# A change to a kernel

A Trainium2 kernel in Tile for eight cores. Each change is traced through the code before it is run; then its result is given, and at the end why.

## The inputs

From the reference program:

~~~python
D_MODEL = 1024
BATCH = 1
SEQ = 2048
DEPTH = 1
N_META = 16
D_MIX = D_MODEL
CONV_WIDTH = D_MIX // 4
HG_WIDTH = D_MIX // 2
HG_HEAD_DIM = 128
HG_HEADS = HG_WIDTH // HG_HEAD_DIM
POOL_WIDTH = D_MIX - CONV_WIDTH - HG_WIDTH
POOL_WINDOWS = (2, 4, 8, 16)
POOL_GROUPS = len(POOL_WINDOWS)
POOL_GROUP_DIM = POOL_WIDTH // POOL_GROUPS
SHORT_CONV_K = 3
FFN_CONV_K = 3
D_FF = 2816
CHUNK = 64
D_IN = 3 * CONV_WIDTH + 4 * HG_WIDTH + POOL_WIDTH
ALPHA = (2 * DEPTH) ** 0.25
BETA = (8 * DEPTH) ** -0.25
LN_EPS = 1e-5
RMS_EPS = 1e-6
F_FLOOR = 1e-30
SPLIT_SIZES = (CONV_WIDTH,) * 3 + (HG_WIDTH,) * 4 + (POOL_WIDTH,)
SPLIT_IDX = tuple(int(s) for s in np.cumsum(SPLIT_SIZES)[:-1])
kernel_name = "hymba_conv_hgrn2_pool_deepnorm"
_first_inputs = setup_float32
_narrow_inputs = setup_float32
~~~

The reference program's inputs, by name, type and shape, before any split over the cores:

~~~text
x: bfloat16 [1, 2048, 1024]
meta_tokens: bfloat16 [16, 1024]
hg_lower_bounds: bfloat16 [1, 512]
w_in: bfloat16 [1, 1024, 3072]
w_conv: bfloat16 [1, 256, 3]
w_pool: bfloat16 [1, 4, 64, 64]
pool_scale: bfloat16 [1, 256]
hg_norm_g: bfloat16 [1, 128]
w_o: bfloat16 [1, 1024, 1024]
ln1_g: bfloat16 [1, 1024]
ln1_b: bfloat16 [1, 1024]
w_up: bfloat16 [1, 1024, 5632]
w_ffn_conv: bfloat16 [1, 5632, 3]
b_ffn_conv: bfloat16 [1, 5632]
w_down: bfloat16 [1, 2816, 1024]
ln2_g: bfloat16 [1, 1024]
ln2_b: bfloat16 [1, 1024]
~~~

## The kernel

This version passes the check below. Parts that the changes do not touch are left out, as marked.

~~~python
import numpy as np
import ml_dtypes
import concourse.bass as bass
import concourse.tile as tile
from concourse import mybir
from concourse.libnrt import PhysicalAddress, get_dma_mask_from_physical, logical_to_physical_core_id
F32 = mybir.dt.float32
BF = mybir.dt.bfloat16
U8 = mybir.dt.uint8
ALU = mybir.AluOpType
ACTF = mybir.ActivationFunctionType
P = 128
HALO = 18
NT = 274
NY = 258
ALPHA = 2.0 ** 0.25
LN_EPS = 1e-5
RMS_EPS = 1e-6
F_FLOOR = 1e-30
WCOLS = 80
def input_shard_spec():
    return {}
def _core_table():
    t = np.zeros((8, P, WCOLS), np.float32)
    for c in range(8):
        for j in range(8):
            t[c, :, 16 + j] = 1.0 if j < c else 0.0
            t[c, :, 24 + j] = 0.0 if j < c else 1.0
        t[c, :64, 68] = 1.0 / 2
        t[c, 64:, 68] = 1.0 / 4
        t[c, :64, 69] = 1.0 / 8
        t[c, 64:, 69] = 1.0 / 15 if c == 0 else 1.0 / 16
        t[c, :64, 70] = 1.0 / 2
        t[c, 64:, 70] = 1.0 / 4
        t[c, :64, 71] = 1.0 / 8
        t[c, 64:, 71] = 1.0 / 16
        t[c, :, 72] = np.repeat([1, -1], 64)
        t[c, :, 73] = np.repeat([1, 1, -1, -1], 32)
        t[c, :, 74] = np.repeat([1, -1, 1, -1], 32)
        t[c, :, 75] = np.repeat([1, -1, -1, 1], 32)
    return t
def _masks():
    s = np.arange(P)[:, None]
    t = np.arange(P)[None, :]
    ms = [(s // 4 == t // 4) & (s <= t), (s // 16 == t // 16) & (s // 4 < t // 4), (s // 64 == t // 64) & (s // 16 < t // 16)]
    m = np.stack(ms, 1).astype(np.uint8)
    return np.repeat(m[:, :, None, :], 4, axis=2)
def _early_table():
    t = np.zeros((8, P, 34), np.float32)
    for c in range(8):
        if c:
            t[c, :HALO, :HALO] = np.eye(HALO)
            t[c, :, 18:34] = 8192.0
        else:
            t[c, HALO:HALO + 16, 2:18] = np.eye(16)
            t[c, :, 18:20] = 8192.0
    return t.astype(ml_dtypes.bfloat16)
def _rev(ap):
    dims = [list(d) for d in ap.ap]
    st, n = dims[-1]
    dims[-1] = [-st, n]
    return bass.AP(tensor=ap.tensor, offset=ap.offset + st * (n - 1), ap=dims)
def _address(logical, arm):
    return PhysicalAddress.from_phys(logical_to_physical_core_id(logical, arm.node_id_4), node_id=arm.node_id_4)
def _mask(src, dst, arm):
    return get_dma_mask_from_physical(logical_to_physical_core_id(src, arm.node_id_4), logical_to_physical_core_id(dst, arm.node_id_4))
def kernel(tc, ins, outs):
    nc = tc.nc
    out = outs[0]
    PSUM = bass.MemoryType.PSUM
    with (
        nc.allow_low_precision("bf16 compute"),
        tc.tile_pool(name="cst", bufs=1) as cst,
        tc.tile_pool(name="big", bufs=1) as big,
        tc.tile_pool(name="work", bufs=2) as work,
        tc.tile_pool(name="psum", bufs=8, space=PSUM) as psum,
    ):
        def ps(name):
            return psum.tile([P, 512], F32, tag="ps", name=name)
        core_d = nc.inline_tensor(_core_table(), name="core_table")
        mask_d = nc.inline_tensor(_masks(), name="mask_table")
        a32 = np.kron(np.ones((4, 4), np.float32), np.eye(32, dtype=np.float32))
        avg_d = nc.inline_tensor(np.stack([a32 / 4, a32 / 1024, a32 / -1024], 1), name="avg_table")
        early_d = nc.inline_tensor(_early_table(), name="early_table")
        ident_d = nc.inline_tensor(np.eye(P, dtype=np.float32).astype(ml_dtypes.bfloat16), name="ident_table")
        OFF_B, OFF_C, OFF_D = 49152, 98304, 114688
        x2 = ins["x"][0]
        ct = cst.tile([P, WCOLS], F32, name="ct")
        identt = cst.tile([P, P], BF, name="identt")
        onest = cst.tile([P, P], BF, name="onest")
        meant = cst.tile([P, P], BF, name="meant")
        aidentt = cst.tile([P, P], BF, name="aidentt")
        ident, ones, mean, aident = identt[:], onest[:], meant[:], aidentt[:]
        early = cst.tile([P, 34], BF, name="early")
        dg, hbig = early[0:HALO + 16, 0:18], early[:, 18:34]
        warm = cst.tile([P, P], BF, name="warm")
        nc.vector.memset(warm[:], 1.0)
        msk = cst.tile([P, 3, 512], U8, name="msk")
        xm = [big.tile([P, 1024], BF, offset=OFF_D + 2048 * i, name=f"xm{i}") for i in range(2)]
        xh = big.tile([HALO + 16, 1024], BF, offset=OFF_D + 4096, name="xh")
        w_in = ins["w_in"][0].rearrange("(k p) n -> p k n", p=P)
        cols = dict(f=(1280, 512), i=(1792, 512), q=(768, 512), g=(2304, 512),
                    p=(2816, 256), c=(0, 768))
        W = {}
        off = 0
        for nm, (c0, n) in cols.items():
            W[nm] = big.tile([P, 8, n], BF, offset=off, name=f"win_{nm}")
            off += 16 * n
        vecs = cst.tile([P, P], BF, name="vecs")
        fct = cst.tile([P, 384], BF, name="fct")
        nc.gpsimd.memset(vecs[:], 0.0)
        nc.gpsimd.memset(fct[:], 0.0)
        def load_w(nm, k0=0, k1=8, eng=nc.sync):
            c0, n = cols[nm]
            eng.dma_start(W[nm][:, k0:k1, :], w_in[:, k0:k1, c0:c0 + n])
        nc.gpsimd.dma_start(xh[HALO:HALO + 16, :], ins["meta_tokens"][:, :])
        nc.scalar.dma_start(identt[:], ident_d[:])
        load_w("f", 0, 1, nc.scalar)
        pid = nc.sync.partition_id()
        nc.sync.dma_start(xm[0][:], x2[bass.ds(pid * 256, 128), :])
        nc.sync.dma_start(xh[0:HALO, :], x2[bass.ds(((pid + 7) % 8) * 256 + 238, HALO), :])
        nc.sync.dma_start(xm[1][:], x2[bass.ds(pid * 256 + 128, 128), :])
        pid2 = nc.scalar.partition_id()
        nc.scalar.dma_start(early[:], early_d[bass.ds(pid2, 1)].rearrange("o p w -> p (o w)"))
        load_w("f", 1, 2, nc.scalar)
        load_w("f", 2, 4)
        load_w("f", 4, 6)
        load_w("f", 6, 8)
        for h in range(2):
            nc.sync.dma_start(W["q"][:, :, 256 * h:256 * h + 256], w_in[:, :, 768 + 256 * h:1024 + 256 * h])
        load_w("i")
        nc.sync.dma_start(ct[:], core_d[bass.ds(pid, 1)].rearrange("o p w -> p (o w)"))
        nc.sync.dma_start(msk[:], mask_d[:].rearrange("p l h t -> p l (h t)"))
        nc.sync.dma_start(vecs[0:44, :], ins["b_ffn_conv"][0].rearrange("(j p) -> j p", p=P))
        nc.sync.dma_start(vecs[44:52, :], ins["ln1_g"][0].rearrange("(j p) -> j p", p=P))
        nc.sync.dma_start(vecs[52:60, :], ins["ln1_b"][0].rearrange("(j p) -> j p", p=P))
        nc.sync.dma_start(vecs[60:62, :], ins["pool_scale"][0].rearrange("(j p) -> j p", p=P))
        nc.sync.dma_start(vecs[62:63, :], ins["hg_norm_g"][:, :])
        nc.sync.dma_start(fct[0:44, :], ins["w_ffn_conv"][0].rearrange("(j p) t -> j (p t)", p=P))
        nc.sync.dma_start(fct[44:46, :], ins["w_conv"][0].rearrange("(j p) t -> j (p t)", p=P))
        load_w("g")
        load_w("p")
        wpb = cst.tile([P, 2, P], BF, name="wpb")
        nc.gpsimd.memset(wpb[:], 0.0)
        for g in range(4):
            h = (g % 2) * 64
            nc.sync.dma_start(wpb[h:h + 64, g // 2, h:h + 64], ins["w_pool"][0, g])
        load_w("c")
        nc.vector.memset(onest[:], 1.0)
        nc.vector.memset(meant[:], 1.0 / 1024)
        nc.gpsimd.tensor_scalar(aident, ident, ALPHA, None, ALU.mult)
        zero = cst.tile([P, 1], F32, name="zero")
        nc.vector.memset(zero[:], 0.0)
        mhalf = cst.tile([P, 1], F32, name="mhalf")
        nc.vector.memset(mhalf[:], -0.5)
        epsr = cst.tile([P, 2], F32, name="epsr")
        nc.vector.memset(epsr[:, 0:1], RMS_EPS)
        nc.vector.memset(epsr[:, 1:2], LN_EPS)
        def region(start, end):
            at = [start]
            def alloc(name, shape, dtype):
                n = int(np.prod(shape[1:])) * mybir.dt.size(dtype)
                t = big.tile(shape, dtype, offset=at[0], name=name)
                at[0] += (n + 63) // 64 * 64
                assert at[0] <= end, (name, at[0] - end)
                return t
            return alloc
        E = mybir.EngineType
        dt = region(OFF_D + 8192, OFF_D + 61952)
        late = region(OFF_D, OFF_D + 8192)
        bt = region(OFF_B + 4 * 8192, OFF_C)
        NB = 288
        fg = bt("fg", [P, 4, NB], F32)
        R = bt("R", [P, 4, 272], F32)
# ... lines 175 to 177 left out
        KB = [[dt(f"K{i}", [P, 4, NB], BF) for i in range(4)]]
# ... lines 179 to 201 left out
        for lev, u in ((0, 1), (1, 4)):
            for j in (1, 2):
                v = KB[lev][j][:].rearrange("p h (n b) -> p (h n) b", b=4 * u)
                nc.gpsimd.memset(v[:, :, (j + 1) * u:4 * u], 0.0)
        nosync = mybir.DependencyInfo(mybir.DependencyClass.NoSync, mybir.DependencyReason.DATA)
        def table_set(name, after):
            t = nc.scalar.preload_act_table_set(name)
            for a in after:
                tc.add_manual_dep(t.ins, a.ins.name, nosync, reason="table set follows the last user of the one before")
            return t
        def behind(inst, t):
            tc.add_manual_dep(inst.ins, t.ins.name, nosync, reason="uses the table set")
            return inst
        tw = ps("warm")
        def warmup(n):
            for _ in range(n):
                nc.tensor.matmul(tw[:].rearrange("p (a b) -> p a b", a=4), warm[:], warm[:].unsqueeze(1).to_broadcast([P, 4, P]), start=True, stop=True)
        xT = cst.tile([P, 8, NT], BF, name="xT")
        def xm_tr(T):
            c0 = HALO + T * P
            for k0, n in ((0, 2), (2, 2), (4, 4)):
                pt = psum.tile([P, n, P], BF, tag="ps", name="pt")
                for k in range(n):
                    nc.tensor.transpose(pt[:, k, :], xm[T][:, (k0 + k) * P:(k0 + k + 1) * P], ident)
                (nc.vector.tensor_copy if k0 < 4 else nc.scalar.copy)(xT[:, k0:k0 + n, c0:c0 + P], pt[:])
        nc.scalar.preload_act_table_set("sigmoid_and_others")
        with tc.manual_schedule(engines={E.PE}):
# ... lines 229 to 232 left out
            for k in range(8):
                nc.tensor.matmul(phv[:, k, :], xh[:, k * P:(k + 1) * P], dg, start=True, stop=True)
            nc.vector.tensor_copy(xT[:, :, 0:HALO], phv)
            xm_tr(1)
            warmup(1)
        A = [late("A0", [P, 4, NT], BF), late("A1", [P, 4, P + HALO], BF), late("A2", [P, 4, 32], BF)]
        for a in A:
            nc.gpsimd.memset(a[:], 0.0)
        def inproj(w, m, c0=0):
            t = ps("pin")
            for k in range(8):
                nc.tensor.matmul(t[:, c0:NT], W[w][:, k, m * P:(m + 1) * P], xT[:, k, c0:NT], start=(k == 0), stop=(k == 7))
            return t
        K0 = KB[0][0]
        sigs = []
        tf = [ps(f"pf{h}") for h in range(4)]
        for k0, k1 in ((0, 1), (1, 2), (2, 4), (4, 6), (6, 8)):
            for h in range(4):
                for k in range(k0, k1):
                    nc.tensor.matmul(tf[h][:, 0:NT], W["f"][:, k, h * P:(h + 1) * P], xT[:, k, :], start=(k == 0), stop=(k == 7))
                    if k == 0:
                        nc.tensor.matmul(tf[h][:, 0:16], ones, hbig, start=False, stop=False, skip_group_check=True)
        for h in range(4):
            sigs.append(nc.scalar.activation(fg[:, h, 0:NT], tf[h][:, 0:NT], ACTF.Sigmoid))
            sigs.append(nc.scalar.activation(K0[:, h, 0:NT], tf[h][:, 0:NT], ACTF.Sigmoid, scale=-1.0))
            nc.vector.tensor_scalar(fg[:, h, 0:NT], fg[:, h, 0:NT], F_FLOOR, None, ALU.max)
            nc.vector.tensor_tensor_scan(_rev(R[:, h, 0:271]), _rev(fg[:, h, 1:272]), zero[:].to_broadcast([P, 271]), 1.0, ALU.mult, ALU.add)
            nc.vector.tensor_mul(kd[:, h, 0:272], K0[:, h, 0:272], R[:, h, :])
        dseg = ssend[:, 512:520].bitcast(F32)
# ... lines 262 to 271 left out
        def itok_mm(c):
            t = ps("pi")
            for k in range(8):
                nc.tensor.matmul(t[:], xT[:, k, 128 * c:128 * c + 128], W["i"][:, k, :], start=(k == 0), stop=(k == 7))
            nc.scalar.copy(itok[c][:], t[:])
        def kd_tr(c):
            t = psum.tile([P, 4, P], BF, tag="ps", name="ptk")
            for h in range(4):
                nc.tensor.transpose(t[:, h, :], kd[:, h, C0[c]:C0[c] + 128], ident)
            nc.scalar.copy(kdT[c][:], t[:])
# ... lines 282 to 284 left out
        ti = psum.tile([P, 4, P], BF, tag="ps", name="ti")
# ... lines 286 to 299 left out
        def ksteps(lev, u, nblk, dec):
            for j in (1, 2, 3):
                s = KB[lev][j - 1]
                d = KB[lev][j]
                if u < 16:
                    sv = s[:].rearrange("p h (n b) -> p (h n) b", b=4 * u)
                    dv = d[:].rearrange("p h (n b) -> p (h n) b", b=4 * u)
                    D_ = dec[:, :, j:j + 1].to_broadcast([P, nblk, j * u])
                    nc.vector.tensor_mul(dv[:, :, 0:j * u], sv[:, :, 0:j * u], D_)
                    nc.scalar.copy(dv[:, :, j * u:j * u + u], KB[lev][0][:].rearrange("p h (n b) -> p (h n) b", b=4 * u)[:, :, j * u:j * u + u])
                else:
                    sv = s[:, :, 0:256].rearrange("p h (n b) -> p h n b", b=4 * u)
                    dv = d[:, :, 0:256].rearrange("p h (n b) -> p h n b", b=4 * u)
                    D_ = dec[:, :, :, j:j + 1].to_broadcast([P, 4, 4, j * u])
                    nc.vector.tensor_mul(dv[:, :, :, 0:j * u], sv[:, :, :, 0:j * u], D_)
        def kcopy(lev, u, j):
            dv = KB[lev][j][:, :, 0:256].rearrange("p h (n b) -> p h n b", b=4 * u)
            sv = KB[lev][0][:, :, 0:256].rearrange("p h (n b) -> p h n b", b=4 * u)
            nc.gpsimd.tensor_copy(dv[:, :, :, j * u:j * u + u], sv[:, :, :, j * u:j * u + u])
# ... lines 319 to 331 left out
        nc.vector.tensor_mul(D128[:].unsqueeze(3), D64v[:, :, :, 0:1], D64v[:, :, :, 1:2])
        def evac(lev, c, t, b, t0):
            n = 128 if c < 2 else 32
            r = slice(128 - n, 128)
            def v(x):
                x = x[:, :, 0:n]
                return x[:, :, t0:n] if b >= n else x.rearrange("p h (m b) -> p h m b", b=b)[:, :, :, t0:b]
            m = msk[r, lev, :].rearrange("p (h t) -> p h t", h=4)[:, :, 128 - n:128]
            t = t[r, 0:4 * n].rearrange("p (h t) -> p h t", h=4)
            nc.vector.copy_predicated(v(A[c][r]), v(m), v(t))
        vt = cst.tile([P, 4, 64], F32, name="vt")
        gs = late("gs", [P, 4, NY], BF)
        silus = []
        def gate(h):
            t = inproj("g", h, 16)
            silus.append(behind(nc.scalar.activation(gs[:, h, :], t[:, 16:NT], ACTF.Silu), t_silu))
        def block4(c):
            n, k0 = (128 if c < 2 else 32), C0[c]
            t0 = k0 + 128 - n
            t = ps("pA")
            for h in range(4):
                for j in range(4):
                    nc.tensor.matmul(t[:, h * n + j:(h + 1) * n:4], KB[0][j][:, h, k0:k0 + 128], Q[:, h, t0 + j:t0 + n:4], start=True, stop=True)
            evac(0, c, t, 128, 0)
        with tc.manual_schedule(engines={E.PE}):
# ... lines 357 to 363 left out
            nc.scalar.copy(ssend[:, 0:512], tS[:])
        with tc.collective(replica_groups=[list(range(8))], shared_outs=[srecv[:]], sems=1) as cc:
            (sem,) = cc.sems
            inc = cc.remote_dma_broadcast_einops(srecv[:], ssend[:], remote_sem=sem, repeat="R p f -> S p R f")
            cc.wait_inc(sem, inc, acquire=[srecv[:]])
            trig = cc.last_trigger
        def later(inst):
            tc.add_manual_dep(inst.ins, trig.ins.name, mybir.DependencyInfo(mybir.DependencyClass.Sync, mybir.DependencyReason.DATA), reason="weights queue behind the exchange")
        wo = big.tile([P, 8, 1024], BF, offset=OFF_C, name="wo")
        later(nc.sync.dma_start(wo[:], ins["w_o"][0].rearrange("(k p) n -> p k n", p=P)))
        w_up = ins["w_up"][0].rearrange("(k p) (g n) -> p k g n", p=P, g=2)
        WU = {}
        def load_up(c, o):
            WU[c] = big.tile([P, 8, 2, 256], BF, offset=o, name=f"wup{c}")
            for g in range(2):
                later(nc.sync.dma_start(WU[c][:, :, g, :], w_up[:, :, g, 256 * c:256 * c + 256]))
        for c in range(4):
            load_up(c, OFF_B + 8192 * c)
        l2g = cst.tile([P, 512], BF, name="l2g")
        l2b = cst.tile([P, 512], BF, name="l2b")
        for h in range(2):
            later(nc.sync.dma_start(l2g[64 * h:64 * h + 64, :], ins["ln2_g"][0:1, 512 * h:512 * h + 512].to_broadcast([64, 512])))
            later(nc.sync.dma_start(l2b[64 * h:64 * h + 64, :], ins["ln2_b"][0:1, 512 * h:512 * h + 512].to_broadcast([64, 512])))
        avg = cst.tile([P, 3, P], F32, name="avg")
        later(nc.sync.dma_start(avg[:], avg_d[:]))
        l2gq = cst.tile([P, 256], BF, name="l2gq")
        l2bq = cst.tile([P, 256], BF, name="l2bq")
        for h in range(4):
            later(nc.sync.dma_start(l2gq[32 * h:32 * h + 32, :], ins["ln2_g"][0:1, 256 * h:256 * h + 256].to_broadcast([32, 256])))
            later(nc.sync.dma_start(l2bq[32 * h:32 * h + 32, :], ins["ln2_b"][0:1, 256 * h:256 * h + 256].to_broadcast([32, 256])))
        with tc.manual_schedule(engines={E.PE}):
            block4(1)
            block4(2)
            pv_ = psum.tile([P, 4, P], BF, tag="ps", name="pv_")
# ... lines 398 to 404 left out
        def fcw(jj, tp):
            return vt[:, 1 + tp, jj:jj + 1]
        def wcv(m, tp):
            return vt[:, 1 + tp, 44 + m:45 + m]
        Q4v = Q4[:].rearrange("p h (n b) -> p (h n) b", b=16)
        Q16v = Q16[:].rearrange("p h (n b) -> p (h n) b", b=16)
# ... lines 411 to 413 left out
        yT = big.tile([P, 8, NY], BF, offset=0, name="yT")
        QC = dt("QC", [P, 4, HALO], BF)
        QF = dt("QF", [P, 4, 256], BF)
        QCF = dt("QCF", [P, 4, HALO], BF)
# ... lines 418 to 428 left out
        with tc.manual_schedule(engines={E.PE, E.DVE, E.Pool, E.Activation}):
# ... lines 430 to 471 left out
            def diag(eng, h, j):
                w_ = wgt[:, h, j:j + 1]
                if eng == 0:
                    nc.vector.tensor_scalar(dgm[:, min(h, 2), j, :], ident, w_, None, ALU.mult)
                elif eng == 1:
                    nc.scalar.mul(dgm[:, min(h, 2), j, :], ident, w_)
                else:
                    nc.gpsimd.tensor_scalar(dgm[:, min(h, 2), j, :], ident, w_, None, ALU.mult)
            pvs = []
            def pool_in(m):
                t = inproj("p", m)
                v = bt2(f"pv{m}", [P, NT], F32)
                nc.scalar.copy(v[:], t[:, 0:NT])
                pvs.append(v)
# ... lines 486 to 491 left out
            for h in range(4):
                nc.tensor.matmul(t[:, h * 32 + 16:h * 32 + 32], KB[2][0][:, h, 160:288], Q16[:, h, 272:288], start=True, stop=True)
            evac(2, 2, t, 128, 16)
            for c in range(2):
                c0 = 128 * c
                t = ps("pA")
                for h in range(4):
                    for j in (1, 2, 3):
                        o_ = t[:, h * 128:(h + 1) * 128].rearrange("p (m b) -> p m b", b=64)[:, :, 16 * j:16 * j + 16]
                        r_ = Q16[:, h, c0:c0 + 128].rearrange("p (m b) -> p m b", b=64)[:, :, 16 * j:16 * j + 16]
                        nc.tensor.matmul(o_, KB[2][j - 1][:, h, c0:c0 + 128], r_, start=True, stop=True)
                evac(2, c, t, 64, 16)
            t = ps("pAx")
            tv = t[:].rearrange("p (c h t) -> p c h t", c=2, h=4)
            for c in range(2):
                for h in range(4):
                    nc.tensor.matmul(tv[:, c, h, :], K64[:, h, 128 * c:128 * c + 128], Q64[:, h, 128 * c + 64:128 * c + 128], start=True, stop=True)
            tx = tv
            t = ps("pAB")
            tab = t[:].rearrange("p (h t) -> p h t", h=4)
            for h in range(4):
                nc.tensor.matmul(tab[:, h, :], K128[:, h, 0:128], Q128[:, h, 128:256], start=True, stop=True)
            t = ps("pAC")
            tv = t[:, 0:8 * HALO].rearrange("p (c h t) -> p c h t", c=2, h=4)
            for h in range(4):
                nc.tensor.matmul(tv[:, 0, h, :], K128[:, h, 0:128], QC[:, h, :], start=True, stop=True)
                nc.tensor.matmul(tv[:, 1, h, :], K128[:, h, 128:256], Q64[:, h, 256:NT], start=True, stop=True)
            pool_in(1)
            nc.scalar.copy(A[0][:, :, 128:256], tab)
# ... lines 521 to 525 left out
            for m in range(2):
                v = pvs[m]
                s = work.tile([P, NT], F32, name="pl_s", tag="w", bufs=10)
                s2 = bt2("pl_s2", [P, NT], F32) if m == 0 else work.tile([P, NT], F32, name="pl_s2", tag="w", bufs=10)
# ... lines 530 to 534 left out
                else:
                    nc.gpsimd.tensor_add(s2[:, 3:NT], s[:, 3:NT], s[:, 1:NT - 2])
                    s8 = work.tile([P, NT], F32, name="pl_s8", tag="w", bufs=10)
# ... lines 538 to 542 left out
            def conv_a(m):
                tcc = inproj("c", 2 + m, 14)
                cc_s = work.tile([P, NT], F32, name="cc_s", tag="w", bufs=10)
                nc.scalar.copy(cc_s[:, 14:NT], tcc[:, 14:NT])
                return cc_s
            def conv_b(m, cc_s):
                tcv = inproj("c", 4 + m, 14)
                pr = work.tile([P, NT], F32, name="pr", tag="w", bufs=10)
                nc.vector.tensor_mul(pr[:, 14:NT], cc_s[:, 14:NT], tcv[:, 14:NT])
                cv = work.tile([P, NY], F32, name="cv", tag="w", bufs=10)
                nc.scalar.mul(cv[:], pr[:, 16:NT], wcv(m, 2))
                return pr, cv
            def conv_c(m, tp, pr, cv):
                nc.vector.scalar_tensor_tensor(cv[:], pr[:, 14 + tp:NT - 2 + tp], wcv(m, tp), cv[:], ALU.mult, ALU.add)
            def conv_d(m, cv):
                tcb = inproj("c", m, 16)
                nc.vector.tensor_mul(yT[:, m, :], cv[:], tcb[:, 16:NT])
# ... lines 560 to 563 left out
            pd = [work.tile([P, NY], BF, name="pl_d", tag="wb", bufs=5) for m in range(2)]
            def pool_d(m):
                fin, v, d = fins[m], pvs[m], pd[m]
                nc.vector.scalar_tensor_tensor(d[:], fin[:, 16:NT], ct[:, 70 + m:71 + m], v[:, 16:NT], ALU.mult, ALU.subtract)
            def pool_e(m):
                fin, v, d = fins[m], pvs[m], pd[m]
                nc.vector.scalar_tensor_tensor(d[:, 0:1], fin[:, 16:17], ct[:, 68 + m:69 + m], v[:, 16:17], ALU.mult, ALU.subtract)
            acc = bt2("acc", [P, P], F32)
            def acc_step(j):
                sj, wj = srecv[:, j, 256:384], wgt[:, 2, j:j + 1]
                if j == 0:
                    nc.vector.tensor_scalar(acc[:], sj, wj, None, ALU.mult)
                else:
                    nc.vector.scalar_tensor_tensor(acc[:] if j < 6 else Sin[:, 256:384], sj, wj, acc[:], ALU.mult, ALU.add)
            acc_step(0)
            pool_d(0)
# ... lines 580 to 588 left out
            def pool_m(m):
                t2 = ps("ppool")
                nc.tensor.matmul(t2[:, 0:NY], wpb[:, m, :], pd[m][:], start=True, stop=True)
                nc.scalar.mul(yT[:, 6 + m, :], t2[:, 0:NY], psc[:, m:m + 1])
            for hs, follow in (((0, 1), lambda: (pool_m(0), pool_d(1))), ((3,), lambda: (pool_e(1), conv_c(0, 0, *x0), conv_c(1, 1, *x1_), conv_c(1, 0, *x1_)))):
# ... lines 594 to 601 left out
            for h in range(4):
                t = to[h]
                hs = slice(128 * h, 128 * h + 128)
                nc.tensor.matmul(t[:, 16:NT], itok[0][:, hs], A[0][:, h, 16:NT], start=True, stop=False, skip_group_check=True)
                nc.tensor.matmul(t[:, 128:NT], itok[1][:, hs], A[1][:, h, :], start=False, stop=False, skip_group_check=True)
                nc.tensor.matmul(t[:, 256:NT], itok[2][:, hs], A[2][:, h, 0:HALO], start=False, stop=False, skip_group_check=True)
            for h in range(4):
                t = to[h]
                hs = slice(128 * h, 128 * h + 128)
                nc.tensor.matmul(t[:, 16:256], Sin[:, hs], QF[:, h, 16:256], start=False, stop=False, skip_group_check=True)
                nc.tensor.matmul(t[:, 256:NT], Sin[:, hs], QCF[:, h, :], start=False, stop=True, skip_group_check=True)
            pool_m(1)
        with tc.manual_schedule(engines={E.PE, E.DVE, E.Activation}):
            lnx = []
            og = [bt2(f"og{h}", [P, NY], F32) for h in range(4)]
            def rms_a(h):
                t = to[h]
                sq = work.tile([P, NY], BF, name="sq", tag="wb", bufs=5)
                nc.scalar.activation(sq[:], t[:, 16:NT], ACTF.Square)
                nc.vector.tensor_mul(og[h][:], t[:, 16:NT], gs[:, h, :])
                return sq
            def rms_b(hs, sqs):
                rl = [work.tile([P, NY], F32, name="rl", tag="w", bufs=10) for h in hs]
                for h, r in zip(hs, rl):
                    t2 = ps("pss")
                    nc.tensor.matmul(t2[:, 0:NY], ones, sqs[h][:], start=True, stop=True)
                    behind(nc.scalar.activation(r[:], t2[:, 0:NY], ACTF.Ln, bias=epsr[:, 0:1], scale=1.0 / 128), t_ln)
                for r in rl:
                    lnx.append(behind(nc.scalar.activation(r[:], r[:], ACTF.Exp, scale=-0.5), t_ln))
                return rl
            def rms_c(h, rl):
                nc.vector.scalar_tensor_tensor(yT[:, 2 + h, :], og[h][:], gno, rl[:], ALU.mult, ALU.mult)
            sqs = [rms_a(h) for h in range(4)]
            conv_d(0, x0[1])
# ... lines 636 to 644 left out
        HW = NY // 2
# ... lines 646 to 648 left out
        x1 = big.tile([P, 8, NY], BF, offset=OFF_D + 56320, name="x1")
        KO = (6, 7, 0, 1, 2, 3, 4, 5)
        GRP = ((0, 1, 2), (3, 4, 5), (6, 7))
        tmq = [None, None]
        def zsum(t, H, fs):
            n, f0, f1 = len(fs), fs[0], fs[-1] + 1
            cs = slice(H * HW, H * HW + HW)
            nc.vector.scalar_tensor_tensor(z[:, f0:f1, cs], xT[:, f0:f1, 16 + H * HW:16 + H * HW + HW], ALPHA,
                                           t[:, 0:HW * n].rearrange("p (f t) -> p f t", t=HW), ALU.mult, ALU.add)
            nc.scalar.activation(zsq[:, f0:f1, cs], z[:, f0:f1, cs], ACTF.Square)
        def mix_mm(t, H, i_, f, ks):
            for k in ks:
                nc.tensor.matmul(t[:, i_ * HW:i_ * HW + HW], wo[:, k, f * P:(f + 1) * P], yT[:, k, H * HW:H * HW + HW], start=(k == KO[0]), stop=(k == KO[7]))
        def stats(H, g):
            cs = slice(H * HW, H * HW + HW)
            if g == 0:
                t = ps("pst")
                tmq[H] = (t[:, 0:HW], t[:, 256:256 + HW])
            tm, tq = tmq[H]
            for f in GRP[g]:
                nc.tensor.matmul(tm, mean, z[:, f, cs], start=(f == 0), stop=(f == 7), skip_group_check=True)
                nc.tensor.matmul(tq, mean, zsq[:, f, cs], start=False, stop=(f == 7), skip_group_check=True)
        ND = [[ln(f"zn{H}{g}", [P, 2, HW], F32) for g in range(4)] for H in range(2)]
        RS = [ln(f"rs{H}", [P, HW], F32) for H in range(2)]
        M2 = [ln(f"m2{H}", [P, HW], F32) for H in range(2)]
        def rstd(H):
            tm, tq = tmq[H]
            rs, m2 = RS[H], M2[H]
            nc.scalar.activation(m2[:], tm, ACTF.Square)
            nc.vector.tensor_sub(rs[:], tq, m2[:])
            nc.vector.tensor_scalar(rs[:], rs[:], 0.0, None, ALU.max)
            behind(nc.scalar.activation(rs[:], rs[:], ACTF.Ln, bias=epsr[:, 1:2]), t_ln)
            lnx.append(behind(nc.scalar.activation(rs[:], rs[:], ACTF.Exp, scale=-0.5), t_ln))
        def center(H, g):
            nc.vector.tensor_sub(ND[H][g][:], z[:, 2 * g:2 * g + 2, H * HW:H * HW + HW], tmq[H][0].unsqueeze(1).to_broadcast([P, 2, HW]))
        def scale(H, g):
            zn, cs = ND[H][g], slice(H * HW, H * HW + HW)
            nc.vector.tensor_mul(zn[:], zn[:], RS[H][:].unsqueeze(1).to_broadcast([P, 2, HW]))
            f = 2 * g
            nc.scalar.activation(x1[:, f, cs], zn[:, 0, :], ACTF.Identity, bias=l1b[:, f:f + 1], scale=l1g[:, f:f + 1])
            nc.gpsimd.tensor_scalar(x1[:, f + 1, cs], zn[:, 1, :], l1g[:, f + 1:f + 2], l1b[:, f + 1:f + 2], ALU.mult, ALU.add)
        WD = [big.tile([P, 11, 1024], BF, offset=OFF_D + 22528 * i, name=f"wdn{i}") for i in range(2)]
        w_dn = ins["w_down"][0].rearrange("(j p) n -> p j n", p=P)
        act = big.tile([P, 22, 256], BF, offset=OFF_D + 45056, name="act")
        def up_mm(t, j, g, c0, n, ks=range(8)):
            wt = WU[j // 2]
            o = (j % 2) * P
            for k in ks:
                nc.tensor.matmul(t[:, c0:c0 + n], wt[:, k, g, o:o + P], x1[:, k, c0:c0 + n], start=(k == 0), stop=(k == 7))
        pre = {}
        NPRE = 3
        def up_pre(H, ks, banks):
            for b in banks:
                up_mm(pre[b], b[0], b[1], H * HW, HW, ks)
# ... lines 703 to 763 left out
        PIECES = tuple((32 * q, 32) for q in range(8))
        NQ = len(PIECES)
        NX = NQ - 1
        SPLIT = (0, 14, 14, 14, 14, 14, 14, 12)
        obl = cst.tile([P, 256], BF, name="obl")
        xr, xc, off = [], [], 0
        for t0, n in PIECES[:NX]:
            xr.append(big.tile([P, 8 * n // P, P], BF, offset=off, name=f"xr{len(xr)}"))
            xc.append(big.tile([P, 8 * n // P, P // n, n], BF, offset=OFF_C + off, name=f"xc{len(xc)}"))
            off += 16 * n
        assert off <= 8192
        def tokens_first(q):
            t0, n = PIECES[q]
            nc.gpsimd.tensor_copy(xc[q][:], x1[:, :, 2 + t0:2 + t0 + n].rearrange("p (h f) t -> p f h t", h=P // n))
            nc.sync.dma_start_transpose(xr[q][:], xc[q][:].rearrange("p f h t -> p (f h t)"))
        for i in range(2):
            nc.sync.dma_start(WD[i][:], w_dn[:, 11 * i:11 * i + 11, :])
        silus2 = []
        def glu(j, u):
            sl = work.tile([P, 256], F32, name="sl", tag="w", bufs=10)
            silus2.append(behind(nc.scalar.activation(sl[:], u[0][:], ACTF.Silu), t_silu2))
            (nc.gpsimd if j < 20 else nc.vector).tensor_mul(act[:, j, :], sl[:], u[1][:])
        with tc.manual_schedule(engines={E.DVE, E.Activation}):
            before = None
            for j in range(22):
                tt = []
                for g in range(2):
                    if (j, g) in pre:
                        tt.append(pre[j, g])
                    else:
                        tt.append(ps("pup"))
                        up_mm(tt[g], j, g, 0, NY)
                u = []
                for g in range(2):
                    jj = 22 * g + j
                    a = work.tile([P, 256], F32, name=f"u{g}", tag="w", bufs=10)
                    nc.scalar.activation(a[:], tt[g][:, 2:NY], ACTF.Identity, bias=fcb[:, jj:jj + 1], scale=fcw(jj, 2))
                    nc.vector.scalar_tensor_tensor(a[:], tt[g][:, 1:NY - 1], fcw(jj, 1), a[:], ALU.mult, ALU.add)
                    nc.vector.scalar_tensor_tensor(a[:], tt[g][:, 0:256], fcw(jj, 0), a[:], ALU.mult, ALU.add)
                    u.append(a)
                if before:
                    glu(*before)
                if 3 <= j < 3 + NX:
                    tokens_first(j - 3)
                before = (j, u)
            glu(*before)
        gat, off = [], OFF_B
        for q, (t0, n) in enumerate(PIECES):
            gat.append(big.tile([P, 8, 8 * n], BF, offset=off, name=f"gat{q}"))
            off += 128 * n
        mvs = [cst.tile([P, 11], F32, name=f"mv{q}") for q in range(NQ)]
        for mv in mvs:
            nc.gpsimd.memset(mv[:], 1.0)
            nc.gpsimd.memset(mv[:, 2:3], LN_EPS)
        def down(t, q, js):
            t0, n = PIECES[q]
            w = 8 * n
            ts = slice(t0, t0 + n)
            for j in js:
                for h in range(P // n):
                    nc.tensor.matmul(t[n * h:n * h + n, 0:w], act[:, j, ts], WD[j // 11][:, j % 11, w * h:w * h + w],
                                     start=(j == 0), stop=(j == 21), tile_position=(0, n * h))
                if j == 19 and q >= NX:
                    for f in range(w // P):
                        for h in range(P // n):
                            nc.tensor.matmul(t[n * h:n * h + n, f * P:(f + 1) * P], x1[:, h * w // P + f, 2 + t0:2 + t0 + n], aident,
                                             start=False, stop=False, tile_position=(0, n * h))
        def ln2_a(q, t):
            st = work.tile([P, 6], F32, name="st")
            nc.vector.bn_stats(st[:], t[:, 0:8 * PIECES[q][1]])
            mv = mvs[q]
            nc.vector.bn_aggr(mv[:, 0:2], st[:])
            m, c = P // PIECES[q][1] - 1, 72 if PIECES[q][1] == 64 else 73
            nc.vector.tensor_scalar(bass.AP(tensor=mv.tensor, offset=mv[:, 3:4].offset, ap=[list(mv[:, 3:4].ap[0]), [m + 2, 2], [1, m]]),
                                    ct[:, c:c + m].unsqueeze(1).to_broadcast([P, 2, m]), mv[:, 0:1], None, ALU.mult)
            return mv
        def ln2_last(t):
            junk = big.tile([P, 256], F32, offset=OFF_C + 12288, name="junk")
            sq, sm = mvs[NQ - 1], mvs[0]
            nc.scalar.activation(junk[:], t[:, 0:256], ACTF.Square, accum_out=sq[:, 0:1])
            nc.vector.tensor_reduce(sm[:, 0:1], t[:, 0:256], mybir.AxisListType.X, ALU.add)
            th = ps("ph2")
            for h in range(4):
                o = slice(32 * h, 32 * h + 32)
                nc.tensor.matmul(th[o, 2:3], avg[:, 2, o], sm[:, 0:1], start=True, stop=True, tile_position=(0, 32 * h))
                nc.tensor.matmul(th[o, 0:1], avg[:, 1, o], sm[:, 0:1], start=True, stop=True, tile_position=(0, 32 * h))
                nc.tensor.matmul(th[o, 1:2], avg[:, 1, o], sq[:, 0:1], start=True, stop=True, tile_position=(0, 32 * h))
            r2 = work.tile([P, 20], F32, name="r2")
            nc.vector.tensor_scalar(r2[:, 17:18], th[:, 0:1], th[:, 2:3], th[:, 1:2], ALU.mult, ALU.add)
            nc.vector.tensor_scalar(r2[:, 18:19], r2[:, 17:18], 0.0, LN_EPS, ALU.max, ALU.add)
            nc.gpsimd.tensor_tensor(r2[:, 19:20], r2[:, 18:19], mhalf[:], ALU.pow)
            y = work.tile([P, 256], F32, name="y32")
            nc.vector.scalar_tensor_tensor(y[:], t[:, 0:256], th[:, 0:1], l2gq[:], ALU.subtract, ALU.mult)
            return y, r2
        def ln2_b(q, t, mv):
            n = PIECES[q][1]
            w = 8 * n
            th = ps("ph2")
            np_ = P // n
            for h in range(np_):
                o = slice(n * h, n * h + n)
                nc.tensor.matmul(th[o, 0:2 * np_ + 3], avg[:, 0, o], mv[:, 0:2 * np_ + 3], start=True, stop=True, tile_position=(0, n * h))
            r2 = work.tile([P, 20], F32, name="r2")
            nc.vector.tensor_copy(r2[:, 0:2 * np_ + 3], th[:, 0:2 * np_ + 3])
            nc.vector.scalar_tensor_tensor(r2[:, 11:12 + np_], r2[:, 1:np_ + 2], 1.0, r2[:, np_ + 2:2 * np_ + 3], ALU.mult, ALU.mult, accum_out=r2[:, 18:19])
            nc.gpsimd.tensor_tensor(r2[:, 19:20], r2[:, 18:19], mhalf[:], ALU.pow)
            y = work.tile([P, w], F32, name=f"y{n}")
            nc.vector.scalar_tensor_tensor(y[:], t[:, 0:w], r2[:, 0:1], (l2g if n == 64 else l2gq)[:], ALU.subtract, ALU.mult)
            return y, r2
        def ln2_c(q, y, r2):
            ob = gat[q][:, 0] if q < NQ - 1 else obl[:]
            if q < NQ - 2:
                nc.scalar.mul(y[:], y[:], r2[:, 19:20])
                nc.gpsimd.tensor_add(ob, y[:], (l2b if PIECES[q][1] == 64 else l2bq)[:])
                return ob
            nc.vector.scalar_tensor_tensor(ob, y[:], r2[:, 19:20], (l2b if PIECES[q][1] == 64 else l2bq)[:], ALU.mult, ALU.add)
            return ob
        with tc.collective(replica_groups=[list(range(8))], shared_outs=[g_[:] for g_ in gat], sems=NQ) as cc:
            def send(q, ob):
                for arm in tc.SwitchCoreId([E.Pool], n=256):
                    rank, first = arm.logical % 8, arm.logical - arm.logical % 8
                    if rank:
                        cc.remote_dma(gat[q][:, rank], ob, remote_sem=cc.sems[q], pid=_address(first, arm).pnc,
                                      routing_id=_address(first, arm).rid, dma_engine_mask=_mask(first + rank, first, arm))
                    elif q == 0:
                        cc.wait_entry_barrier(synchronizes=[])
                    elif q == NQ - 1:
                        nc.gpsimd.dma_start(rows(q)[:, :, 0], obl[:])
            def rows(q):
                t0, n = PIECES[q]
                return out[0].rearrange("(r t) (h f) -> h t r f", r=8, f=8 * n)[:, t0:t0 + n]
            def store(qs):
                for arm in tc.SwitchCoreId([E.Pool, E.SP, E.Activation] if NQ - 1 in qs else [E.Pool, E.SP], n=256):
                    first = arm.logical - arm.logical % 8
                    if arm.logical == first:
                        for q in qs:
                            n = PIECES[q][1]
                            r0 = 1 if q == NQ - 1 else 0
                            cc.wait_inc(cc.sems[q], sum(bin(_mask(first + r, first, arm)).count("1") for r in range(1, 8)), acquire=[gat[q][:]])
                            for h in range(P // n):
                                (nc.sync if h < 2 or q < NQ - 2 else nc.scalar).dma_start(rows(q)[h][:, r0:8], gat[q][n * h:n * h + n, r0:8])
            with tc.manual_schedule(engines={E.PE, E.DVE}):
                prev = None
                for q in range(NQ):
                    t = ps('pd')
                    down(t, q, range(SPLIT[q]))
                    if prev:
                        yr = ln2_b(q - 1, *prev)
                        send(q - 1, ln2_c(q - 1, *yr))
                        if q - 1 < NQ - 2:
                            store((q - 1,))
                    down(t, q, range(SPLIT[q], 22))
                    if q < NX:
                        w = 8 * PIECES[q][1]
                        tz = big.tile([P, w], F32, offset=OFF_C + 8192 + 2048 * (q % 2), name=f"tz{q}")
                        nc.vector.scalar_tensor_tensor(tz[:], xr[q][:].rearrange("p f t -> p (f t)"), ALPHA, t[:, 0:w], ALU.mult, ALU.add)
                        t = tz
                    prev = (t, ln2_a(q, t)) if q < NQ - 1 else None
                yr = ln2_last(t)
                send(NQ - 1, ln2_c(NQ - 1, *yr))
            store((NQ - 2, NQ - 1))
~~~

## The check

Each version is built for the chip and then run in the instruction-level simulator with its race detector on. The run must end, and the outputs must be finite and agree with the reference within bounds. A version can fail by a data race, a semaphore race, a deadlock, NaN or inf, wrong values, a read of memory that it has not written, or a refusal by the build. The simulator fills memory that was never written with NaN and refuses most reads of bytes that still belong to an earlier tile. Tile gives a tile its slot at its first write; tiles of one tag take their slots in the order in which the code first writes them, while other ready work may be reordered; a deadlock over slots is found when the kernel is built.

## Change 1, to the kernel above

~~~diff
--- before.py
+++ after.py
@@ -80,7 +80,7 @@
         core_d = nc.inline_tensor(_core_table(), name="core_table")
         mask_d = nc.inline_tensor(_masks(), name="mask_table")
         a32 = np.kron(np.ones((4, 4), np.float32), np.eye(32, dtype=np.float32))
-        avg_d = nc.inline_tensor(np.stack([a32 / 4, a32 / 1024, a32 / -1024], 1), name="avg_table")
+        avg_d = nc.inline_tensor(np.stack([a32 / 4, a32 / 8, a32 / 1024], 1), name="avg_table")
         early_d = nc.inline_tensor(_early_table(), name="early_table")
         ident_d = nc.inline_tensor(np.eye(P, dtype=np.float32).astype(ml_dtypes.bfloat16), name="ident_table")
         OFF_B, OFF_C, OFF_D = 49152, 98304, 114688
@@ -837,20 +837,22 @@
             nc.vector.tensor_scalar(bass.AP(tensor=mv.tensor, offset=mv[:, 3:4].offset, ap=[list(mv[:, 3:4].ap[0]), [m + 2, 2], [1, m]]),
                                     ct[:, c:c + m].unsqueeze(1).to_broadcast([P, 2, m]), mv[:, 0:1], None, ALU.mult)
             return mv
+        lst = cst.tile([P, 12], F32, name="lst")
+        eps2 = cst.tile([P, 2], F32, name="eps2")
+        nc.gpsimd.memset(eps2[:, 0:1], 0.0)
+        nc.gpsimd.memset(eps2[:, 1:2], 2 * LN_EPS)
         def ln2_last(t):
-            junk = big.tile([P, 256], F32, offset=OFF_C + 12288, name="junk")
-            sq, sm = mvs[NQ - 1], mvs[0]
-            nc.scalar.activation(junk[:], t[:, 0:256], ACTF.Square, accum_out=sq[:, 0:1])
-            nc.vector.tensor_reduce(sm[:, 0:1], t[:, 0:256], mybir.AxisListType.X, ALU.add)
             th = ps("ph2")
-            for h in range(4):
-                o = slice(32 * h, 32 * h + 32)
-                nc.tensor.matmul(th[o, 2:3], avg[:, 2, o], sm[:, 0:1], start=True, stop=True, tile_position=(0, 32 * h))
-                nc.tensor.matmul(th[o, 0:1], avg[:, 1, o], sm[:, 0:1], start=True, stop=True, tile_position=(0, 32 * h))
-                nc.tensor.matmul(th[o, 1:2], avg[:, 1, o], sq[:, 0:1], start=True, stop=True, tile_position=(0, 32 * h))
+            nc.tensor.matmul(th[:, 0:2], avg[:, 1], eps2[:], start=True, stop=False)
+            nc.vector.bn_stats(lst[:, 0:6], t[:, 0:256])
+            nc.vector.tensor_tensor(lst[:, 7:11:3], lst[:, 1:5:3], lst[:, 1:5:3], ALU.mult)
+            nc.tensor.matmul(th[:, 1:2], avg[:, 2], lst[:, 2:3], start=False, stop=False)
+            nc.tensor.matmul(th[:, 1:2], avg[:, 2], lst[:, 5:6], start=False, stop=False)
+            nc.tensor.matmul(th[:, 0:2], avg[:, 1], lst[:, 1:8:6], start=False, stop=False)
+            nc.tensor.matmul(th[:, 0:2], avg[:, 1], lst[:, 4:11:6], start=False, stop=True)
             r2 = work.tile([P, 20], F32, name="r2")
-            nc.vector.tensor_scalar(r2[:, 17:18], th[:, 0:1], th[:, 2:3], th[:, 1:2], ALU.mult, ALU.add)
-            nc.vector.tensor_scalar(r2[:, 18:19], r2[:, 17:18], 0.0, LN_EPS, ALU.max, ALU.add)
+            nc.vector.tensor_scalar(r2[:, 17:18], th[:, 0:1], th[:, 0:1], th[:, 1:2], ALU.mult, ALU.subtract)
+            nc.vector.tensor_scalar(r2[:, 18:19], r2[:, 17:18], -1.0, LN_EPS, ALU.mult, ALU.max)
             nc.gpsimd.tensor_tensor(r2[:, 19:20], r2[:, 18:19], mhalf[:], ALU.pow)
             y = work.tile([P, 256], F32, name="y32")
             nc.vector.scalar_tensor_tensor(y[:], t[:, 0:256], th[:, 0:1], l2gq[:], ALU.subtract, ALU.mult)
@@ -879,29 +881,31 @@
             nc.vector.scalar_tensor_tensor(ob, y[:], r2[:, 19:20], (l2b if PIECES[q][1] == 64 else l2bq)[:], ALU.mult, ALU.add)
             return ob
         with tc.collective(replica_groups=[list(range(8))], shared_outs=[g_[:] for g_ in gat], sems=NQ) as cc:
+            def by_row(q, ob):
+                return ob.rearrange("(h t) f -> t h f", t=PIECES[q][1])
             def send(q, ob):
                 for arm in tc.SwitchCoreId([E.Pool], n=256):
                     rank, first = arm.logical % 8, arm.logical - arm.logical % 8
                     if rank:
-                        cc.remote_dma(gat[q][:, rank], ob, remote_sem=cc.sems[q], pid=_address(first, arm).pnc,
+                        cc.remote_dma(gat[q][:, rank], by_row(q, ob), remote_sem=cc.sems[q], pid=_address(first, arm).pnc,
                                       routing_id=_address(first, arm).rid, dma_engine_mask=_mask(first + rank, first, arm))
-                    elif q == 0:
-                        cc.wait_entry_barrier(synchronizes=[])
-                    elif q == NQ - 1:
-                        nc.gpsimd.dma_start(rows(q)[:, :, 0], obl[:])
+                    else:
+                        if q == 0:
+                            cc.wait_entry_barrier(synchronizes=[])
+                        nc.gpsimd.dma_start(rows(q)[:, 0], by_row(q, ob))
             def rows(q):
                 t0, n = PIECES[q]
-                return out[0].rearrange("(r t) (h f) -> h t r f", r=8, f=8 * n)[:, t0:t0 + n]
+                return out[0].rearrange("(r t) (h f) -> (t h) r f", r=8, f=8 * n)[t0 * P // n:t0 * P // n + P]
             def store(qs):
                 for arm in tc.SwitchCoreId([E.Pool, E.SP, E.Activation] if NQ - 1 in qs else [E.Pool, E.SP], n=256):
                     first = arm.logical - arm.logical % 8
                     if arm.logical == first:
                         for q in qs:
                             n = PIECES[q][1]
-                            r0 = 1 if q == NQ - 1 else 0
                             cc.wait_inc(cc.sems[q], sum(bin(_mask(first + r, first, arm)).count("1") for r in range(1, 8)), acquire=[gat[q][:]])
-                            for h in range(P // n):
-                                (nc.sync if h < 2 or q < NQ - 2 else nc.scalar).dma_start(rows(q)[h][:, r0:8], gat[q][n * h:n * h + n, r0:8])
+                            for h in range(2):
+                                o = slice(64 * h, 64 * h + 64)
+                                (nc.sync if h == 0 or q < NQ - 2 else nc.scalar).dma_start(rows(q)[o, 1:8], gat[q][o, 1:8])
             with tc.manual_schedule(engines={E.PE, E.DVE}):
                 prev = None
                 for q in range(NQ):
~~~

### Trace

1. The diff in order.
 - `avg_d`: plane 1 becomes `a32 / 8`, plane 2 becomes `a32 / 1024`; plane 0 keeps `a32 / 4`.
 - `lst` [128,12] and `eps2` [128,2], F32, are new in `cst`; two Pool memsets fill `eps2`.
 - `ln2_last` loses `junk`, `sq`, `sm` and the twelve column-tiled matmuls. It gains `bn_stats`, a squaring `tensor_tensor` and five full-width matmuls into one `th` bank (tag `ps`).
 - The variance lines become `ALU.subtract`, then `mult` by -1.0 and `max`.
 - `by_row` reorders the source of `remote_dma`. Rank 0 now stores its own rows for every q from `ob`.
 - `rows` becomes `(t h) r f`; `store` uses two 64-partition DMAs over r = 1..7.

2. Space and initialisation. `lst` holds 48 bytes and `eps2` 8, under 200 bytes after padding, so no sum is needed. Both `eps2` columns are memset before the first matmul reads them. `lst[:, 0:6]` is written by `bn_stats`. The slice `7:11:3` names 7 and 10, written from `1:5:3`, which names 1 and 4. The matmuls read columns 2, 5, {1,7} (`1:8:6`) and {4,10} (`4:11:6`). Columns 6, 8, 9 and 11 are never written, and no slice names them.

3. Does the new arithmetic give mean and variance? A 256-column row splits in `bn_stats` into two halves of 128, each with count, mean and count times variance. The Trainium skill does not give that layout; the six columns and the use made of them agree with it. Plane 1 sums four partitions with weight 1/8 over two halves: eight means over 8 is the row mean in `th[:, 0]`. Column 1 receives 4/8 · 2e-5 = 1e-5 from `eps2`, the sum of eight count-variances over 1024, and the eight squared means over 8. That is E[x²] + eps. Then `mean*mean - th1` is -(var + eps); times -1.0 and `max` with `LN_EPS` gives a positive base for the power -0.5. The values are right and no NaN can arise here.

4. Does the accumulation group survive its partial writes? The first matmul has `start=True` on `th[:, 0:2]` over all 128 partitions, so every quadrant's bits are cleared and then set for columns 0 and 1. The Trainium skill's PSUM page states that later matmuls without `first_mm` add where the bit is set, so `th[:, 1:2]` adds and the last two add on both columns. No second start opens in that bank. For the group check, `down` already writes `t[..., f * P:(f + 1) * P]` with `start=False` inside a wider open group, without a skip flag. `stop=True` closes the full range.

5. Operands and neighbours. Two of the moving operands are F32 slices with free steps of 6, legal in SBUF. `avg[:, 1]` is [128,128] F32, and `a32` is symmetric, so the transpose is harmless. `tensor_scalar` takes one PSUM tensor and two PSUM pointer scalars; only the tensor counts against the one-input limit. The early `eps2` matmul stands on PE after the last `down` and depends only on `avg`, `eps2` and a bank, so it cannot wait on DVE work queued behind it. `bn_stats`, the square and the two changed r2 lines are DVE instructions on tiles, and Tile orders the cross-engine reads. `mvs[7]` keeps unused memsets; the removed ScalarE Square leaves no orphan wait.

6. `rows`. With n = 32, w = 256: in `out`, t steps 1024 and h steps 256, and 4 · 256 = 1024, so `(t h)` merges with step 256. For q = 0 the slice is 0:128, for q = 3 it is 384:512, for q = 7 it is 896:1024. Each core block has 256 · 4 = 1024 such rows, so the slices cover it once. `store` writes columns 1..7 for partitions 0:64 and 64:128; rank 0's own DMA writes column 0. Nothing overlaps in DRAM, and no row is left out.

7. Counts and waits. `wait_inc` still sums the masks of ranks 1..7, and each of those ranks still makes one `remote_dma` per q. For q = 0, rank 0 executes the barrier wait and then its store. At q = 6, `store` waits until the last pair, as the omitted `q - 1 < NQ - 2` case requires. The semaphore arithmetic is unchanged. So far the change is consistent.

8. `by_row`. For q = 0, `ob = gat[0][:, 0]`, 128 partitions by 256 elements. `"(h t) f -> t h f"` with t = 32 gives shape (32, 4, 256): dim 0 steps one partition 32 times, dim 1 steps 32 partitions 4 times, then f. The destination `gat[0][:, rank]` is (128, 256), 32768 elements on either side. An unequal shape is not itself a refusal for `dma_start`: the old line `dma_start(rows(q)[:, :, 0], obl[:])` paired (4,32,256) with (128,256).

9. Can that source be addressed? The Trainium skill's DMA page names this shape, an SBUF tensor viewed as `(k p) f -> p k f`: it builds, but the partition comes from dim 0 alone and later steps run along that partition's row. `gat[0]` has 8 · 256 = 2048 elements per partition, so dim 1 steps 32 · 2048 = 65536 elements, or 131072 bytes. From offset `OFF_B` = 49152, h = 0 reads the intended data of partitions 0..31. At h = 1 it reaches at least 180224, above the `big` regions whose last end is 114688 + 61952 = 176640, so other storage is read. At h = 2 it is at least 311296, past the 224 KiB (229376 bytes) a partition has. At h = 3 it is further still.

10. Middle and last trips. q = 3 has the same row length and fails alike. q = 7 uses `obl`, row 256 elements, step 8192 elements or 16384 bytes: it stays within the partition for small h but reads bytes that are not `obl`. The exemption on that page is for a destination walked through a shape register; this is a source. Rank 0's `dma_start(rows(q)[:, 0], by_row(q, ob))` has the same source pattern. If the pattern is read flat instead, partition h·32 + t goes to row t·4 + h, which agrees with `rows`, and the result would be right.

11. Weighing. The LN2 arithmetic, the group, the counts and the DRAM tiling all close. The open fault is the partition step in the second dimension of `by_row`. It would be met at the first send, on every core, as an access outside the tile and outside the partition, before any comparison of values. The forecast is therefore an out-of-bounds or foreign read, with a considerable remainder for a flat reading of the pattern, under which the version would pass.

Verdict before the run: it reads memory that it has not written, or goes out of bounds (chance of passing: 44 in 100).

### Result

The version was refused by the build.

~~~text
AssertionError: expected contiguous dims after the partition dim: ap=[[2048, 32], [65536, 4], [1, 256]]
~~~

## Trying a fix

Step 9 found this fault: `by_row` puts a partition step in the second dimension. In the message, `[2048, 32]` is t over partitions of a `gat[q]` with 8 * 256 elements a row, `[65536, 4]` is h at 32 * 2048, and `[1, 256]` is f.

~~~diff
--- before.py
+++ after.py
@@ -882,19 +882,17 @@
             return ob
         with tc.collective(replica_groups=[list(range(8))], shared_outs=[g_[:] for g_ in gat], sems=NQ) as cc:
-            def by_row(q, ob):
-                return ob.rearrange("(h t) f -> t h f", t=PIECES[q][1])
             def send(q, ob):
                 for arm in tc.SwitchCoreId([E.Pool], n=256):
                     rank, first = arm.logical % 8, arm.logical - arm.logical % 8
                     if rank:
-                        cc.remote_dma(gat[q][:, rank], by_row(q, ob), remote_sem=cc.sems[q], pid=_address(first, arm).pnc,
+                        cc.remote_dma(gat[q][:, rank], ob, remote_sem=cc.sems[q], pid=_address(first, arm).pnc,
                                       routing_id=_address(first, arm).rid, dma_engine_mask=_mask(first + rank, first, arm))
                     else:
                         if q == 0:
                             cc.wait_entry_barrier(synchronizes=[])
-                        nc.gpsimd.dma_start(rows(q)[:, 0], by_row(q, ob))
+                        nc.gpsimd.dma_start(rows(q)[:, :, 0], ob)
             def rows(q):
                 t0, n = PIECES[q]
-                return out[0].rearrange("(r t) (h f) -> (t h) r f", r=8, f=8 * n)[t0 * P // n:t0 * P // n + P]
+                return out[0].rearrange("(r t) (h f) -> h t r f", r=8, f=8 * n)[:, t0:t0 + n]
             def store(qs):
                 for arm in tc.SwitchCoreId([E.Pool, E.SP, E.Activation] if NQ - 1 in qs else [E.Pool, E.SP], n=256):
@@ -904,7 +902,6 @@
                             n = PIECES[q][1]
                             cc.wait_inc(cc.sems[q], sum(bin(_mask(first + r, first, arm)).count("1") for r in range(1, 8)), acquire=[gat[q][:]])
-                            for h in range(2):
-                                o = slice(64 * h, 64 * h + 64)
-                                (nc.sync if h == 0 or q < NQ - 2 else nc.scalar).dma_start(rows(q)[o, 1:8], gat[q][o, 1:8])
+                            for h in range(P // n):
+                                (nc.sync if h < 2 or q < NQ - 2 else nc.scalar).dma_start(rows(q)[h][:, 1:8], gat[q][n * h:n * h + n, 1:8])
             with tc.manual_schedule(engines={E.PE, E.DVE}):
                 prev = None
~~~

Every SBUF side now keeps its partitions in dim 0, and the h and t order is made in DRAM by `rows`. Rank 0 still stores its own rows for every q, column 0 apart from columns 1 to 7, and the send counts stay. The split destination (4, 32, 256) already passed with `obl`; with a `gat[q]` column it is new. The refusal also hid the untested `th` group and `bn_stats` arithmetic, which the trace finds sound, so passing is likely. Chance of passing: 82 in 100.

The patched version passed the check.

The run confirms that the refusal goes with `by_row`, and that rank 0 can store from a `gat[q]` column. Both calls lost that source together, so it does not show which one was refused; no hunk was tested alone, and nothing was run on a chip. The patch cures the fault for the check. It gives up the `(t h)` order and the two 64-partition stores, but keeps the new LN2 arithmetic and rank 0's own stores.

## Why change 1 failed

The rule enforced is the message's own: the dims after the partition dim must be contiguous. Here `[65536, 4]` before `[1, 256]` leaves gaps. That rule is wider than the one on the Trainium skill's DMA page, that the partition of an SBUF operand comes from dim 0 alone; the page shows that this view would be wrong even if it were let through. Before the change `ob` went whole to `remote_dma`, and `rows` grouped h, t and r on the DRAM side, where no partition is involved. The message does not name the refused call; `cc.remote_dma` is likely, since the kernel that passes gives a plain `dma_start` the SBUF destination `W["q"][:, :, 256 * h:256 * h + 256]`, whose dims after the partition dim also have gaps.

On a chip. The build refuses this version, so no program exists and nothing reaches a chip.

The trace in hindsight. Step 9 found the right line and the right steps, and a true rule that this view breaks, then chose the wrong way to fail. It took from the DMA page that such a view "builds", which is false of this version, and steps 10 and 11 went on from there to foreign or out-of-bounds reads in a run that never took place. Whether the call itself accepts the operand was never asked.

Step 8 tested only a shape mismatch, and settled it with `dma_start(rows(q)[:, :, 0], obl[:])`, whose SBUF side is a plain [128, 256] tile. In the patched version the source of `remote_dma` is again `ob`, with dim 0 over 128 partitions and one contiguous run behind it. The operand of the change was the first there with a second dim that steps partitions, so a refusal deserved weight.

Step 10's flat reading, under which the version would pass, supports the chance of 44; the cited page gave it no support, since it describes a mis-address.

Steps 3, 4 and 7 hold: the LN2 arithmetic, the accumulation group and the counts stand unchanged in the patched version, which passed.

To carry over. When a change rearranges the SBUF operand of a `remote_dma` or `dma_start`, write out its [step, count] list: if any dim after the first steps whole partitions, expect a refusal by the build or a mis-addressed transfer, even where the flat element order would be right. For a `remote_dma`, check also that the dims after the first are contiguous, since the message asks for that and not only for an absence of partition steps.
